# A change to a kernel

A Trainium2 kernel in raw Bass. Each change is traced through the code before it is run; then its result is given, and at the end why.

## The inputs

From the reference program:

~~~python
D_MODEL = 1024
BATCH = 1
SEQ = 256
DEPTH = 2
GRID_W = 64
CTX_LEN = 256
ROPE_THETA = 10000.0
NORM_EPS = 1e-6
NEG_INF = -1e30
BLOCK = 128
WINDOW = 128
A_HEADS = 8
A_KV_HEADS = 2
A_HEAD_DIM = 64
B_HEADS = 4
B_QK_DIM = 64
B_V_DIM = 2 * B_QK_DIM
A_Q_W = A_HEADS * A_HEAD_DIM
A_KV_W = A_KV_HEADS * A_HEAD_DIM
B_QK_W = B_HEADS * 2 * B_QK_DIM
B_V_W = B_HEADS * B_V_DIM
AB_Q_W = A_Q_W + B_QK_W
AB_IN_W = AB_Q_W + 2 * A_KV_W + B_QK_W + B_V_W
AB_OUT_W = A_Q_W + B_V_W
C_HEADS = 16
C_Q_LORA = 384
C_KV_LORA = 256
C_NOPE = 64
C_ROPE = 32
C_V = 64
C_IN_W = C_Q_LORA + C_KV_LORA + C_ROPE
C_OUT_W = C_HEADS * C_V
FFN_HIDDEN = ((8 * D_MODEL + 3 * 256 - 1) // (3 * 256)) * 256
N_EVEN = (DEPTH + 1) // 2
N_ODD = DEPTH // 2
F32 = jnp.float32
DEPTH_2 = 1
HGRN_HEADS = 4
HGRN_DK = 128
HGRN_DV = 128
HGRN_WIDTH = HGRN_HEADS * HGRN_DK
HGRN_CHUNK = 64
SGU_GROUPS = 4
SGU_CHUNK = 128
SGU_WIDTH = 512
SGU_GROUP_DIM = SGU_WIDTH // SGU_GROUPS
N_EXPERTS = 16
EXPERT_FF = 2048
def setup_inputs(seed=0):
    out = dict(first_inputs(seed))
    for name, value in second_inputs(seed + 1).items():
        if name != "x":
            out[name + "_2"] = value
    return out
def setup_inputs(seed=0):
    import zlib
    import numpy as np
    out = dict(_drawn_inputs(seed))
    spreads = {}
    factors = {'ab_sink': 8.0,
     'diff_lambda': 2.82,
     'diff_subln_g': 2.972,
     'mla_q_norm_g': 8.0,
     'mla_kv_norm_g': 3.647,
     'ctx_2': 6.524,
     'c_ctx_2': 8.0,
     'ada_b_2': 2.875,
     'norm_mix_w_2': 3.489,
     'norm_ffn_w_2': 3.742,
     'hgrn_lb_logits_2': 8.0,
     'hgrn_norm_w_2': 8.0,
     'sgu_norm_w_2': 6.056,
     'sgu_b_2': 6.521}
    for name, (base, spread) in spreads.items():
        noise = np.random.default_rng([zlib.crc32(name.encode()), seed]).standard_normal(out[name].shape)
        drawn = base * np.exp(spread * noise) if base else spread * noise
        out[name] = jnp.asarray(drawn.astype(out[name].dtype))
    for name, factor in factors.items():
        out[name] = (out[name] * factor).astype(out[name].dtype)
    return out
~~~

## The kernel

This version passes the check below. Parts that the changes do not touch are left out, as marked.

~~~python
import math
from contextlib import ExitStack
import concourse.bass as bass
import numpy as np
from concourse import mybir
ALU = mybir.AluOpType
ACT = mybir.ActivationFunctionType
F32 = mybir.dt.float32
U8 = mybir.dt.uint8
AX_X = mybir.AxisListType.X
P = 128
D = 1024
KD = D // P
TX = 256
T2 = 2 * TX
HALF = (slice(0, TX), slice(TX, T2))
# ... lines 17 to 23 left out
FFN = ((8 * D + 3 * 256 - 1) // (3 * 256)) * 256
# ... lines 25 to 31 left out
NE, EF, CAP = 16, 2048, 32
# ... lines 33 to 36 left out
BANKS = 8
TURN = 7
SMALL = 16 * 2
FT = {}
_at = 0
for _n, _w in (("ident", 128), ("ones", 128), ("eps", 1), ("perm_c", 128), ("cos_c", 256), ("sin_c", 256),
# ... lines 43 to 56 left out
def tables():
# ... lines 58 to 61 left out
    put("ident", np.eye(P, dtype=np.float32))
    put("ones", np.ones((P, P), np.float32))
    def rope(dim):
# ... lines 65 to 67 left out
        row = (t // GRID_W).astype(np.float32)[:, None] * inv
# ... lines 69 to 72 left out
        for half in (0, 2 * q):
            for i in range(q):
                perm[half + q + i, half + i] = -1.0
                perm[half + i, half + q + i] = 1.0
# ... lines 77 to 90 left out
    put("eps", np.full((P, 1), EPS, np.float32))
# ... lines 92 to 110 left out
        self.sem, self.planned = sem, 0
# ... lines 112 to 115 left out
def build(nc, A, tab_f, tab_m, vrows, out):
    es = ExitStack()
    with es:
        def sb(name, shape, dt=F32):
            return es.enter_context(nc.sbuf_tensor(name, shape, dt))
        def sem(name):
            return es.enter_context(nc.semaphore(name))
        ring = sb("ring", [P, SLOTS, SLOT])
        X = sb("X", [P, KD, T2])
        H = sb("H", [P, KD, T2])
        AR = sb("AR", [P, 15360])
        FTAB = sb("FTAB", [P, FT_W])
        MASK = sb("MASK", [P, MASK_W], U8)
        VEC = sb("VEC", [P, 3 * P])
        MOD = sb("MOD", [P, 3, 48, 2])
# ... lines 131 to 139 left out
        RTR = sb("RTR", [P, 72])
        RWA = sb("RWA", [P, KD, NE])
        LBIAS = sb("LBIAS", [P, 1])
        ps = es.enter_context(nc.psum_tensor("ps", [P, BANKS, 512], F32))
        def ft(name, n=None, p=P):
            o, w = FT[name]
            return FTAB[0:p, o:o + (n or w)]
        def vec(name, i=0, n=1):
            return VEC[:, VT[name] + i:VT[name] + i + n]
        ident, ones = ft("ident"), ft("ones")
# ... lines 150 to 161 left out
        bank_full = [sem(f"bank_full{i}") for i in range(BANKS)]
        bank_free = [sem(f"bank_free{i}") for i in range(BANKS)]
# ... lines 164 to 174 left out
        svr_ready = sem("svr_ready")
        sv_ready = sem("sv_ready")
        y_ready = sem("y_ready")
        aff_ready = sem("aff_ready")
        pick_ready = sem("pick_ready")
        ctx_loaded = sem("ctx_loaded")
        late_loaded = sem("late_loaded")
        exp_ready = sem("exp_ready")
        sel_ready = sem("sel_ready")
        amp_ready = sem("amp_ready")
        fw_loaded = sem("fw_loaded")
        square_ready = sem("square_ready")
        side_loaded = sem("side_loaded")
        gates_ready = sem("gates_ready")
        x_loaded = sem("x_loaded")
        fin_ready = sem("fin_ready")
        rwa_ready = sem("rwa_ready")
        lin_ready = sem("lin_ready")
        squares_ready = Signal(sem("squares_ready"))
        rstd_ready = Signal(sem("rstd_ready"))
        scaled_ready = Signal(sem("scaled_ready"))
        h_ready = Signal(sem("h_ready"))
        side = ("x", "ctx")
# ... lines 198 to 216 left out
        slot_of, after, last_in = [], [], [s - SLOTS for s in range(SLOTS)]
# ... lines 218 to 244 left out
        def ffn_jobs(l):
            w13, w2 = A["ffn_w13"][l], A["ffn_w2"][l]
            for i in range(KF // 2):
                def dst(half):
                    return lambda s: ring[:, s, :].rearrange("p (k g n) -> p k g n", k=KD, g=2)[:, :, half, :]
# ... lines 250 to 255 left out
        for i, (a, b) in enumerate(AB_COLS):
            job(("ab_in", i), rows(A["ab_w_in"][0], 0, D, a, b))
# ... lines 258 to 261 left out
        for i in range(2):
            job(("ab_out", i), rows(A["ab_w_out"][0], 0, D, i * 512, (i + 1) * 512))
# ... lines 264 to 267 left out
        job("mla_q", rows(mw, 0, D, 0, QL))
        job("mla_kv", rows(mw, 0, D, QL, QL + KVL + ROPE))
# ... lines 270 to 279 left out
        for i in range(2):
            job(("mla_out", i), rows(A["mla_w_out"][0], 0, D, i * 512, (i + 1) * 512))
        job("in2_ctx", rows(A["w_in_2"][0], 0, D, 512, 1024))
        ffn_jobs(1)
        for i in range(11):
            c = [512, 1024, 0, 1536, 2048, 2560, 3072, 3584, 4096, 4608, 5120][i]
            job(("in2", i), rows(A["w_in_2"][0], 0, D, c, c + 512))
        job("branch_a", rows(A["w_branch_a_2"][0], 0, 512, 0, D))
        job("branch_b", rows(A["w_branch_b_2"][0], 0, 512, 0, D))
        for i in range(2):
            job(("out2", i), rows(A["w_out_2"][0], 0, D, i * 512, (i + 1) * 512))
        for e in range(NE):
# ... lines 292 to 301 left out
            for i in range(4):
                w = A["expert_w_down_2"][0, e]
                if (e, i) == (NE - 1, 3):
                    job(("dn", e, i), *((lambda s, cc=cc: ring[:, s, cc * D:(cc + 1) * D],
# ... lines 306 to 313 left out
        place, takes = {}, [0] * BANKS
        owed = [0]
        def take(pe, key, fixed=False):
            b = BANKS - 1 if fixed else sum(n for n in takes[:TURN]) % TURN
            use = takes[b]
            takes[b] += 1
            place[key] = (b, use + 1)
            if use:
                pe.wait_ge(bank_free[b], use)
            return b
        def mm(out_, lhsT, rhs, start, stop, full=None):
            m = nc.tensor.matmul(out_, lhsT=lhsT, rhs=rhs, start=start, stop=stop)
            if full is not None:
                m.then_inc(bank_full[full], 1)
            elif owed[0]:
                m.then_inc(weights_used, 1)
                owed[0] -= 1
            return m
# ... lines 332 to 342 left out
        def used():
            owed[0] += 1
            assert owed[0] == 1
        def full_of(eng, key):
            b, use = place[key]
            eng.wait_ge(bank_full[b], use)
            return b
        def freed(eng, key):
            b, use = place[key]
            eng.wait_ge(bank_free[b], use)
        def pe_dense(pe, key, w, col, H_, T, K=KD, M=P, pre=None, between=None):
            b = take(pe, key)
            for k in range(K):
                if pre is not None:
                    pre.ready(pe, k)
                mm(ps[0:M, b, 0:T], w[:, k, col:col + M], H_[:, k, 0:T], k == 0, k == K - 1,
# ... lines 359 to 361 left out
        class Chain:
            def __init__(self, eng, own):
                self.eng, self.own, self.n = eng, own, 0
            def step(self, ins):
                self.n += 1
                ins.then_inc(self.own, 1)
                self.eng.wait_ge(self.own, self.n)
            def mark(self, ins, sig, value):
                s = sig.sem if isinstance(sig, Signal) else sig
                ins.then_inc(s, 1)
                self.eng.wait_ge(s, value)
            def free(self, ins, key):
                b, use = place[key]
                ins.then_inc(bank_free[b], 1)
                self.eng.wait_ge(bank_free[b], use)
        V = nc.vector
        S = nc.scalar
# ... lines 379 to 384 left out
        def pe_vectors(pe):
            pe.wait_ge(small_loaded, SMALL)
            for i in range(3):
                b = take(pe, ("vec", i))
                nc.tensor.transpose(ps[:, b, 0:P], VROW[:, i, :], ident).then_inc(bank_full[b], 1)
# ... lines 390 to 414 left out
        def act_lam(c):
            c.eng.wait_ge(lam_ready, 1)
            c.step(S.activation(LAM[:, 2:4], LAM[:, 0:2], ACT.Exp))
            S.activation(LB[:, 1:3, :], LB[:, 1:3, :], ACT.Exp).then_inc(lam_exp, 1)
        def dve_lam(c):
# ... lines 420 to 422 left out
            c.step(V.tensor_tensor(LB[:, 3, :], LB[:, 1, :], LB[:, 2, :], ALU.add))
            c.step(V.reciprocal(LB[:, 4, :], LB[:, 3, :]))
            c.step(V.tensor_tensor(LB[:, 0, :], LB[:, 1, :], LB[:, 4, :], ALU.mult))
            c.step(V.tensor_scalar(LB[:, 5, :], LB[:, 0, :], -1.0, 1.0, ALU.mult, ALU.add))
        ADA = ar(9728, 3, 512)
        def pe_ada_job(pe, l, n):
            g, i = n // 4, n % 4
            if i == 0:
                take(pe, ("ada", l, g), fixed=True)
            b = place[("ada", l, g)][0]
            w = weights(pe, ("ada", l, n)).rearrange("p (k n) -> p k n", k=2)
            for kk in range(2):
                k = 2 * i + kk
                for j in range(4):
                    mm(ps[32 * j:32 * j + 32, b, :], SC[:, k, l // 2, :], w[:, kk, j * 512:(j + 1) * 512],
                       k == 0, k == 7, b if k == 7 and j == 3 else None)
            used()
        def pe_ada_turn(pe, l, g):
            b = take(pe, ("adaT", l, g))
            freed(pe, ("ada", l, g))
            for i in range(4):
                m = nc.tensor.transpose(ps[:, b, i * P:(i + 1) * P], ADA[:, g, i * P:(i + 1) * P], ident)
# ... lines 445 to 453 left out
        def dve_mods(c, l, lo=0, hi=6):
            n = 8 * (hi - lo)
            bias = vec(f"ada_b{l}", 8 * lo, n).unsqueeze(2).broadcast_to([P, n, 2])
            c.step(V.tensor_tensor(MOD[:, l, 8 * lo:8 * hi, :], MOD[:, l, 8 * lo:8 * hi, :], bias, ALU.add))
            for w in range(2):
                if lo <= 3 * w + 1 < hi:
                    g = vec("norm_g", (l * 4 + 2 * w) * 8, 8) if l < 2 else vec(("norm_mix", "norm_ffn")[w], 0, 8)
                    c.step(V.scalar_tensor_tensor(out=AMP[:, l, w, :, :], in0=MOD[:, l, 24 * w + 8:24 * w + 16, :],
                                                  scalar=1.0, in1=g.unsqueeze(2).broadcast_to([P, 8, 2]),
                                                  op0=ALU.add, op1=ALU.mult))
# ... lines 464 to 490 left out
        def pe_load(pe, name, at, tcs, ready):
            for k in range(KD):
                b = take(pe, (name, k))
                for t in range(tcs):
                    if k == 0:
                        ready(pe, t)
                    m = nc.tensor.transpose(ps[:, b, t * P:(t + 1) * P], at(t, k), ident)
# ... lines 498 to 502 left out
        def act_squares(c, base, chunks, src, sq, wait):
            for k in range(chunks):
                wait(c.eng, k)
                c.mark(S.activation(sq(k), src(k), ACT.Square), squares_ready, base + k + 1)
        def pe_sums(pe, key, chunks, sq, T, wait):
            b = take(pe, key)
            for k in range(chunks):
                wait(pe, k)
                mm(ps[:, b, 0:T], ones, sq(k), k == 0, k == chunks - 1, b if k == chunks - 1 else None)
        def act_rstd(c, key, base, width, T, dst, sig=rstd_ready):
            b = full_of(c.eng, key)
            c.free(S.activation(dst, ps[:, b, 0:T], ACT.Ln, scale=1.0 / width, bias=ft("eps")), key)
            c.mark(S.activation(dst, dst, ACT.Exp, scale=-0.5), sig, base + 1)
        class Pre:
            def __init__(self, name, l, w, halves):
                self.name, self.l, self.w, self.halves, self.T = name, l, w, halves, TX * halves
                self.sq = squares_ready.plan(KD)
                self.rs = rstd_ready.plan(1)
# ... lines 521 to 524 left out
            def act(self, c, wait):
                act_squares(c, self.sq, KD, lambda k: X[:, k, 0:self.T], self.squares, wait)
                act_rstd(c, ("sum", self.name), self.rs, D, self.T, RS[:, 0:self.T])
                for k in range(KD):
                    for h in range(self.halves):
                        n = k * self.halves + h
                        t = slice(h * TX, (h + 1) * TX)
                        c.eng.wait_ge(scaled_ready.sem, self.sc + n + 1)
                        c.mark(S.activation(H[:, k, t], H[:, k, t], ACT.Identity,
                                              bias=MOD[:, self.l, 24 * self.w + k, h:h + 1]), h_ready, self.h + n + 1)
# ... lines 535 to 539 left out
            def dve(self, c):
                c.eng.wait_ge(rstd_ready.sem, self.rs + 1)
                for k in range(KD):
                    for h in range(self.halves):
                        t = slice(h * TX, (h + 1) * TX)
# ... lines 545 to 548 left out
        class PartPre:
# ... lines 550 to 556 left out
            def act_square(self, c, k):
                c.mark(S.activation(H[:, k, self.t], X[:, k, self.t], ACT.Square), part_squares[self.part], self.sq + k + 1)
            def act_rs(self, c):
                act_rstd(c, ("sum", self.name), self.rs, D, TX, RS[:, self.t], part_rstd[self.part])
            def act_shift(self, c, k):
                c.eng.wait_ge(part_scaled[self.part].sem, self.sc + k + 1)
                c.mark(S.activation(H[:, k, self.t], H[:, k, self.t], ACT.Identity,
                                    bias=MOD[:, self.l, 24 * self.w + k, self.part:self.part + 1]),
                       part_h[self.part], self.h + k + 1)
            def pe(self, pe):
                b = take(pe, ("sum", self.name))
                pe.wait_ge(part_sum[self.part].sem, self.sum + 1)
                mm(ps[:, b, 0:TX], ones, H[:, 0, self.t], True, True, b)
            def ready(self, pe, k):
                pe.wait_ge(part_h[self.part].sem, self.h + k + 1)
            def dve_fold(self, c, k):
                c.eng.wait_ge(part_squares[self.part].sem, self.sq + k + 1)
                ins = V.tensor_tensor(H[:, 0, self.t], H[:, 0, self.t], H[:, k, self.t], ALU.add)
# ... lines 575 to 582 left out
        class PartPost:
# ... lines 584 to 592 left out
            def act_chunk(self, c, k, last=True):
                b = full_of(c.eng, self.key(k))
                src = ps[:, b, self.t] if k < self.split else ps[:, b, 0:TX]
                c.mark(S.activation(self.SQ(k)[:, self.t], src, ACT.Square), part_squares[self.part], self.sq + k + 1)
                ins = S.activation(self.Y(k)[:, self.t], src, ACT.Copy, scale=GATE[:, self.l, self.w, k, self.part:self.part + 1])
                (c.free(ins, self.key(k)) if last else c.step(ins))
            def act_rs(self, c):
                act_rstd(c, ("sum", (self.name, self.part)), self.rs, D, TX, RS[:, self.t], part_rstd[self.part])
            def pe(self, pe):
                b = take(pe, ("sum", (self.name, self.part)))
                pe.wait_ge(part_sum[self.part].sem, self.sum + 1)
                mm(ps[:, b, 0:TX], ones, self.SQ(0)[:, self.t], True, True, b)
            def dve_fold(self, c, k):
                c.eng.wait_ge(part_squares[self.part].sem, self.sq + k + 1)
                ins = V.tensor_tensor(self.SQ(0)[:, self.t], self.SQ(0)[:, self.t], self.SQ(k)[:, self.t], ALU.add)
                (c.step(ins) if k < KD - 1 else c.mark(ins, part_sum[self.part], self.sum + 1))
            def dve_add(self, c, k):
                freed(c.eng, self.key(k))
                c.step(V.tensor_tensor(self.Y(k)[:, self.t], self.Y(k)[:, self.t], RS[:, self.t], ALU.mult))
                c.mark(V.tensor_tensor(X[:, k, self.t], X[:, k, self.t], self.Y(k)[:, self.t], ALU.add), part_x[self.part],
# ... lines 613 to 636 left out
        class Attention:
# ... lines 638 to 694 left out
            def act_exp(self, c, i):
# ... lines 696 to 700 left out
                for m in range(2):
                    b = place[("s", g.key, m)][0]
                    c.free(S.activation(PR[:, i % 2, m, 0:g.nk], ps[:, b, 0:g.nk], ACT.Exp, bias=st[:, 2 + m:3 + m],
                                        scale=g.scale, accum_out=st[:, 6 + m:7 + m]), ("s", g.key, m))
# ... lines 705 to 754 left out
        class Pairs:
# ... lines 756 to 819 left out
            def dve_gated(self, c, p, half, src):
                c.eng.wait_ge(silu_ready.sem, self.silu + 2 * p + half + 1)
# ... lines 822 to 824 left out
            def dve(self, c):
                last = len(self.at) - 1
# ... lines 827 to 1099 left out
        def dve_subln(c, i):
            h = step_of(i, 9)
            if h is not None:
                c.eng.wait_ge(rstd_ready.sem, sub_rs + h + 1)
# ... lines 1104 to 1310 left out
        def dve_mla_in(c):
            c.eng.wait_ge(rstd_ready.sem, lat_rs + 1)
# ... lines 1313 to 1316 left out
            c.eng.wait_ge(rstd_ready.sem, lat_rs + 2)
# ... lines 1318 to 1480 left out
        def pe_hgrn_scores(pe):
# ... lines 1482 to 1487 left out
            for n, s in enumerate(LEV):
                pe_beside(pe, beside(n))
                pe.wait_ge(qk_ready, n + 2)
                for jc in range(2):
                    b = take(pe, ("lev", n, jc))
                    ic = 1 - jc if s == P else jc
                    for h in range(HH):
                        mm(ps[:, b, h * P:(h + 1) * P], KES[n % 2][:, h, jc * P:(jc + 1) * P],
# ... lines 1496 to 1500 left out
            for g in range(2):
                b = take(pe, ("o2", g))
                for a in range(2):
                    h = 2 * g + a
                    o = ps[:, b, a * TX:(a + 1) * TX]
                    for jc in range(2):
                        mm(o, V2[:, jc, h * P:(h + 1) * P], score_t(jc)[:, h, :], jc == 0, False)
                    mm(o, STATE[:, 0, h, :], QES[0][:, h, :], False, False)
                    mm(o, STATE[:, 1, h, :], KES[0][:, h, :], False, True, b if a else None)
        def act_hgrn_scores(c):
            act_beside(c, BESIDE[0:2])
            for n in range(len(LEV)):
                for i, e in enumerate((EQ, EK)):
                    c.eng.wait_ge(diff_ready, 2 * n + i + 1)
                    c.mark(S.activation(e, e, ACT.Exp), decay_ready, 2 * n + i + 1)
                act_beside(c, beside(n))
            c.eng.wait_ge(qk_ready, len(LEV) + 1)
            for d in range(2):
                c.mark(S.activation((EQ, EK)[d], BC[d][:, :, 0:TX], ACT.Exp), decay_ready, 2 * len(LEV) + d + 1)
        def exponents(c, n, key):
            s = LEV[n]
            e = (EQ, EK)[key].rearrange("p h (n w) -> p h n w", w=2 * s)
            half = slice(0, s), slice(s, 2 * s)
            for d in range(2):
# ... lines 1525 to 1527 left out
                x = half[d] if key else half[1 - d]
# ... lines 1529 to 1573 left out
        SVW = BC[0][:, :, TX:T2]
# ... lines 1575 to 1588 left out
        def pe_square_sum(pe, k):
            b = place["sum", "pre2f"][0]
            pe.wait_ge(squares_ready.sem, pre2f.sq + k + 1)
            mm(ps[:, b, 0:TX], ones, pre2f.squares(k), k == 0, k == KD - 1, b if k == KD - 1 else None)
        def pe_gates(pe):
# ... lines 1594 to 1607 left out
            for g in range(4):
                m = nc.tensor.transpose(ps[:, b, g * P:(g + 1) * P], WS[:, g, :], ident)
            m.then_inc(bank_full[b], 1)
            b = take(pe, "lbias")
            for k in range(KD):
                mm(ps[0:NE, b, 0:1], RW[:, k, :], MOD[:, 2, 24 + k, 0:1], k == 0, k == KD - 1, b if k == KD - 1 else None)
            freed(pe, "wst")
            for t in range(2):
                pe.wait_ge(sv_ready, t + 1)
                b = take(pe, ("mix", t))
                for g in range(4):
                    mm(ps[:, b, g * P:(g + 1) * P], ft("ones", P, 1), SGB[0:1, g * P:(g + 1) * P], True, False)
                    mm(ps[:, b, g * P:(g + 1) * P], sv(t, g), WST[:, g, :], False, True,
# ... lines 1621 to 1633 left out
            for n in range(KD):
# ... lines 1635 to 1639 left out
                if n == 2:
                    take(pe, ("sum", "pre2f"), fixed=True)
                if n >= 2:
                    pe_square_sum(pe, n - 2)
        def act_gates(c):
            for g in range(2):
                freed(c.eng, ("o2", g))
                c.mark(S.activation(HSQ[:, g, :], O2[:, 2 * g:2 * g + 2, :].rearrange("p a t -> p (a t)"), ACT.Square),
# ... lines 1648 to 1660 left out
            c.step(S.activation(SGS[:, 0:8], SGS[:, 0:8], ACT.Ln, scale=1.0 / P, bias=ft("eps")))
            S.activation(SGS[:, 0:8], SGS[:, 0:8], ACT.Exp, scale=-0.5).then_inc(svr_ready, 1)
        def dve_gates(c):
            for g in range(2):
                c.eng.wait_ge(rstd_ready.sem, h_rs + g + 1)
# ... lines 1666 to 1672 left out
            for t in range(2):
                half = SVW[:, 2 * t:2 * t + 2, :]
                if t == 0:
                    c.eng.wait_ge(gates_ready, 2)
                c.step(V.tensor_tensor(YA[:, 2 * t:2 * t + 2, :], half, half, ALU.mult))
# ... lines 1678 to 1687 left out
            for t in range(2):
# ... lines 1689 to 1691 left out
                half = SVW[:, 2 * t:2 * t + 2, :]
                c.mark(V.tensor_tensor(half, half, SGN.rearrange("p (a t) -> p a t", a=2), ALU.mult), sv_ready, t + 1)
# ... lines 1694 to 1701 left out
            for n in range(KD):
                b = full_of(c.eng, ("yb", n))
                c.free(V.tensor_tensor(gate(8 + n), gate(8 + n), ps[:, b, 0:TX], ALU.mult), ("yb", n))
                c.mark(V.tensor_tensor(YA[:, n, :], YA[:, n, :], gate(8 + n), ALU.add), y_ready, n + 1)
            for k in range(KD):
                b = full_of(c.eng, ("y2", k))
                c.free(V.scalar_tensor_tensor(out=X[:, k, 0:TX], in0=ps[:, b, 0:TX], scalar=MOD[:, 2, 16 + k, 0:1],
                                              in1=X[:, k, 0:TX], op0=ALU.mult, op1=ALU.add), ("y2", k))
        HTOK = ar(0, 2, D)
# ... lines 1711 to 1713 left out
        YE = ar(9216, 4, D)
# ... lines 1715 to 1717 left out
        CNT = spent[:, 1344:1352]
# ... lines 1719 to 1721 left out
        FLAT = H[:].rearrange("p k t -> p (k t)")
        XT = FLAT[:, 0:2 * D].rearrange("p (t n) -> p t n", t=2)
        OUT = FLAT[:, 2 * D:4 * D].rearrange("p (t n) -> p t n", t=2)
        LAST_SG, LAST_YE, LAST_GF = (FTAB[:, FT["perm_c"][0] + a * TX:FT["perm_c"][0] + (a + 1) * TX] for a in range(3))
        GFR, FWR = X[:, 0:4, TX:T2], X[:, 4:8, TX:T2]
        AFF, RANK, RST = RTR[:, 0:32], RTR[:, 32:64], RTR[:, 64:72]
        aff3, rank3 = (a.rearrange("p (t e) -> p t e", t=2) for a in (AFF, RANK))
        def pe_xs(pe, g):
            pe.wait_ge(pick_ready, 1 if g == 0 else 2)
            for half in range(2):
                b = take(pe, ("xs", g, half))
                for k in range(4):
                    for t in range(2):
                        mm(ps[:, b, k * P:(k + 1) * P], HTOK[:, t, (2 * half + k // 2) * 256 + k % 2:(2 * half + k // 2 + 1) * 256:2],
                           PICK[:, t, g * P:(g + 1) * P], t == 0, t == 1, b if k == 3 and t == 1 else None)
        def act_xs(c, g):
            for half in range(2):
                b = full_of(c.eng, ("xs", g, half))
                c.free(S.activation(XS[g][:, 4 * half:4 * half + 4, :],
                                    ps[:, b, :].rearrange("p (k s) -> p k s", k=4), ACT.Copy), ("xs", g, half))
        def pe_route(pe, pre):
            b = take(pe, "logits")
            pe.wait_ge(rwa_ready, 1)
            for k in range(KD):
# ... lines 1746 to 1748 left out
                mm(ps[0:NE, b, 0:TX], RWA[:, k, :], X[:, k, 0:TX], k == 0, k == KD - 1, b if k == KD - 1 else None)
            def tokens(t, g):
                b = take(pe, ("htok", t, g))
                for k in range(4):
                    m = nc.tensor.transpose(ps[:, b, k * P:(k + 1) * P], H[:, 4 * g + k, t * P:(t + 1) * P], ident)
# ... lines 1754 to 1757 left out
            for t in range(2):
                m = nc.tensor.transpose(ps[:, b, t * NE:(t + 1) * NE], AFT[0:NE, t * P:(t + 1) * P], ident[0:NE, 0:NE])
# ... lines 1760 to 1762 left out
            for t in range(2):
                m = nc.tensor.transpose(ps[0:NE, b, t * P:(t + 1) * P], aff3[:, t, :], ident)
# ... lines 1765 to 1772 left out
            for t in range(2):
                m = nc.tensor.transpose(ps[:, b, t * NE:(t + 1) * NE], HIT[0:NE, t * P:(t + 1) * P], ident[0:NE, 0:NE])
# ... lines 1775 to 1777 left out
        def act_route(c, pre):
            def shift(k):
                c.eng.wait_ge(scaled_ready.sem, pre.sc + k + 1)
                c.mark(S.activation(H[:, k, 0:TX], H[:, k, 0:TX], ACT.Identity, scale=AMP[:, 2, 1, k, 0:1],
                                    bias=MOD[:, 2, 24 + k, 0:1]), h_ready,
                       pre.h + k + 1)
            act_squares(c, pre.sq, KD, lambda k: X[:, k, 0:TX], pre.squares, lambda e, k: freed(e, ("y2", k)))
            act_rstd(c, ("sum", "pre2f"), pre.rs, D, TX, RS[:, 0:TX])
# ... lines 1786 to 1788 left out
            S.activation(AFF, AFF, ACT.Exp).then_inc(exp_ready, 1)
# ... lines 1790 to 1796 left out
        def dve_route(c):
            b = full_of(c.eng, "logits")
            c.eng.wait_ge(rstd_ready.sem, pre2f.rs + 1)
            c.free(V.tensor_tensor(AFT[0:NE, :], ps[0:NE, b, 0:TX], RS[0:NE, 0:TX], ALU.mult), "logits")
            c.mark(V.tensor_scalar(AFT[0:NE, :], AFT[0:NE, :], LBIAS[0:NE, :], None, ALU.add), lin_ready, 1)
            b = full_of(c.eng, "rt")
            logits = ps[:, b, 0:2 * NE].rearrange("p (t e) -> p t e", t=2)
            c.step(V.reduce_max(RST[:, 0:2], logits, axis=AX_X))
            c.free(V.tensor_tensor(aff3, logits, RST[:, 0:2].unsqueeze(2).broadcast_to([P, 2, NE]), ALU.subtract), "rt")
            c.eng.wait_ge(exp_ready, 1)
            c.step(V.reduce_sum(RST[:, 2:4], aff3, axis=AX_X))
            c.step(V.reciprocal(RST[:, 4:6], RST[:, 2:4]))
            c.mark(V.tensor_tensor(aff3, aff3, RST[:, 4:6].unsqueeze(2).broadcast_to([P, 2, NE]), ALU.mult),
                   aff_ready, 1)
            c.step(V.memset(CNT[0:NE, :], 0.0))
            one = ft("ones", 1, NE).broadcast_to([NE, TX])
# ... lines 1813 to 1816 left out
            for i in range(4):
                c.step(V.max(TOP[0:NE, i, :], src))
                if i < 3:
                    low = TOP[0:NE, i, 7:8]
                    c.step(V.scalar_tensor_tensor(out=hit, in0=aff, scalar=low, in1=one, op0=ALU.is_ge, op1=ALU.mult,
                                                  accum_out=CNT[0:NE, i + 1:i + 2]))
# ... lines 1823 to 1825 left out
            c.step(V.tensor_tensor(at, ft("slot", 8, NE).unsqueeze(1).broadcast_to([NE, 4, 8]),
                                   CNT[0:NE, 0:4].unsqueeze(2).broadcast_to([NE, 4, 8]), ALU.add))
# ... lines 1828 to 1831 left out
            c.step(V.scalar_tensor_tensor(out=over, in0=aff, scalar=least, in1=one, op0=ALU.is_gt, op1=ALU.mult,
                                          accum_out=CNT[0:NE, 5:6]))
            c.step(V.tensor_scalar(CNT[0:NE, 6:7], CNT[0:NE, 5:6], -1.0, float(CAP), ALU.mult, ALU.add))
            c.step(V.tensor_scalar(even, aff, least, None, ALU.is_equal))
            c.step(V.tensor_tensor_scan(left, one, even, 0.0, ALU.mult, ALU.add))
            c.step(V.scalar_tensor_tensor(out=even, in0=left, scalar=CNT[0:NE, 6:7], in1=even, op0=ALU.is_le,
                                          op1=ALU.mult))
            c.step(V.tensor_tensor(over, over, even, ALU.add))
            c.step(V.tensor_tensor_scan(left, one, over, 0.0, ALU.mult, ALU.add))
# ... lines 1841 to 1844 left out
            for lo, hi in ((0, 4), (4, NE)):
                for t in range(2):
                    p3 = PICK[:, t, :].rearrange("p (e s) -> p e s", e=NE)[:, lo:hi, :]
                    ins = V.tensor_tensor(p3, ft("slot").unsqueeze(1).broadcast_to([P, hi - lo, CAP]),
# ... lines 1849 to 1851 left out
        def pe_aside(pe, e):
            if e == 0:
                for half in range(2):
                    b = take(pe, ("gf", half))
                    pe.wait_ge(amp_ready, half + 1)
                    mm(ps[:, b, :], ones, DIAG[:, 4 * half:4 * half + 4, :].rearrange("p k n -> p (k n)"), True, True, b)
            if 1 <= e <= 3:
                pe_xs(pe, e)
            if e == 2:
                pe.wait_ge(pick_ready, 3)
                for h in range(2):
                    b = take(pe, ("sgt", h))
                    for a in range(2):
                        for t in range(2):
                            g = 2 * h + a
                            m = nc.tensor.transpose(ps[:, b, a * TX + t * P:a * TX + (t + 1) * P],
                                                    PICKG[:, t, g * P:(g + 1) * P], ident)
                    m.then_inc(bank_full[b], 1)
            if e in (1, 3):
                t = e // 2
                for g in range(2):
                    b = take(pe, ("xt", t, g))
                    for k in range(4):
                        m = nc.tensor.transpose(ps[:, b, k * P:(k + 1) * P], X[:, 4 * g + k, t * P:(t + 1) * P], ident)
                    m.then_inc(bank_full[b], 1)
        def act_aside(c, e):
            if 1 <= e <= 3:
                act_xs(c, e)
            if e == 2:
                for h in range(2):
                    b = full_of(c.eng, ("sgt", h))
                    if h:
                        for j in range(4):
                            c.step(S.activation(LAST_SG[32 * j:32 * j + 32, :], ps[96:P, b, TX:T2], ACT.Copy))
                    c.free(S.activation(SGT[:, 2 * h:2 * h + 2, :], ps[:, b, :].rearrange("p (a t) -> p a t", a=2), ACT.Copy),
                           ("sgt", h))
            if e in (1, 3):
                t = e // 2
                for g in range(2):
                    b = full_of(c.eng, ("xt", t, g))
                    c.free(S.activation(XT[:, t, g * 512:(g + 1) * 512], ps[:, b, :], ACT.Copy), ("xt", t, g))
# ... lines 1893 to 1898 left out
        def dve_first_expert(c):
            for half in range(2):
                ins = V.tensor_tensor(DIAG[:, 4 * half:4 * half + 4, :], ident.unsqueeze(1).broadcast_to([P, 4, P]),
                                      MOD[:, 2, 40 + 4 * half:44 + 4 * half, 0:1].broadcast_to([P, 4, P]), ALU.mult)
                c.mark(ins, amp_ready, half + 1)
            for half in range(2):
                b = full_of(c.eng, ("gf", half))
                c.free(V.tensor_copy(GFR[:, 2 * half:2 * half + 2, :], ps[:, b, :].rearrange("p (a n) -> p a n", a=2)),
                       ("gf", half))
            for j in range(4):
                r = slice(32 * j, 32 * j + 32)
                c.step(V.tensor_copy(LAST_GF[r, :], GFR[r, j, :]))
        COMBINE = (4, 8, 12, 15)
        def pe_combine(pe, g):
            n = COMBINE[g]
            freed(pe, ("ye", n - 1))
            r = slice(0, 32 * (n - 4 * g))
            for t in range(2):
                for h in range(2):
                    b = take(pe, ("comb", g, t, h))
                    mm(ps[:, b, :], SGT[r, g, t * P:(t + 1) * P], YE[r, g, h * 512:(h + 1) * 512], True, True, b)
        def dve_combine(c, g):
            for t in range(2):
                for h in range(2):
# ... lines 1923 to 1928 stand in the diff
                    b = take(pe, (name, e))
                    if half == 0:
                        for h in range(2):
                            freed(pe, ("xs", e // 4, h))
                    for i in range(4):
                        w = gate_up(pe, e, 4 * half + i)
                        for kk in range(2):
                            k = 2 * i + kk
                            for t in range(4):
                                mm(ps[32 * t:32 * t + 32, b, :], XS[e // 4][:, k, e % 4 * CAP:(e % 4 + 1) * CAP],
                                   w(kk, t), k == 0, k == 7, b if k == 7 and t == 3 else None)
                        used()
                if 1 <= e <= 3:
                    pe_aside(pe, e)
                elif e in COMBINE:
                    pe_combine(pe, COMBINE.index(e))
                b = take(pe, ("ht", e))
                freed(pe, ("hu", e))
                for i in range(4):
                    m = nc.tensor.transpose(ps[:, b, i * P:(i + 1) * P], HS[:, i::4], ident)
# ... lines 1949 to 1954 stand in the diff
                    w = w.rearrange("p (k n) -> p k n", k=4)
                    for cc in range(4):
                        if last:
                            pe.wait_ge(last_loaded[cc], 16)
                        for t in range(4):
                            mm(ps[32 * t:32 * t + 32, b, 0:TX], HT[:, cc, 32 * i:32 * i + 32],
                               w[:, cc, t * TX:(t + 1) * TX], i + cc == 0, i + cc == 6,
                               b if i + cc == 6 and t == 3 else None)
                    if e + 1 < NE or i < 3:
# ... lines 1964 to 1975 stand in the diff
                if e:
                    full_of(c.eng, ("ht", e - 1))
                c.free(S.activation(GT, ps[:, b, :], ACT.Silu), ("hg", e))
                if 1 <= e <= 3:
                    act_aside(c, e)
                b = full_of(c.eng, ("ht", e))
                if e:
                    full_of(c.eng, ("ye", e - 1))
                c.free(S.activation(HT.rearrange("p a b -> p (a b)"), ps[:, b, :], ACT.Copy), ("ht", e))
        def dve_experts(c):
            for e in range(NE):
# ... lines 1987 to 1995 left out
                elif e in COMBINE:
                    if e == COMBINE[0]:
                        for t in range(2):
                            for g in range(2):
                                freed(c.eng, ("xt", t, g))
                    dve_combine(c, COMBINE.index(e))
                b = full_of(c.eng, ("ye", e))
                if e == NE - 1:
                    c.free(V.tensor_tensor(LAST_YE, ps[:, b, 0:TX], LAST_GF, ALU.mult), ("ye", e))
                    continue
                g, q = e // 4, e % 4
                for t in range(4):
                    ins = V.tensor_tensor(YE[32 * q:32 * q + 32, g, t * TX:(t + 1) * TX], ps[32 * t:32 * t + 32, b, 0:TX],
                                          GFR[32 * t:32 * t + 32, t, :], ALU.mult)
                    if t < 3:
                        c.step(ins)
# ... lines 2012 to 2040 stand in the diff
        y_at = [ar(0, KD, T2), ar(4096, KD, T2)]
        post0a = [PartPost("y0", 0, 0, p, lambda k: y_at[0][:, k, :], lambda k: y_at[1][:, k, :]) for p in range(2)]
        pre0f = [PartPre("pre0f", 0, 1, p) for p in range(2)]
        yf = ar(11264, KD, T2)
        def block_sums(at):
            return [[ar(at + 1536 * q + 512 * a, 4, P) for a in range(3)] for q in range(2)]
        pairs0 = Pairs(0, 2, TX, H, HID, block_sums(12288),
                       [ring[:, held_slot, 1024 * a:1024 * (a + 1)].rearrange("p (k t) -> p k t", k=4) for a in range(4)],
# ... lines 2049 to 2052 left out
        lat_rs, krope, qrope = rstd_ready.plan(2), roped.plan(1), roped.plan(4)
# ... lines 2054 to 2063 left out
        h_sq, h_rs, og_o = squares_ready.plan(2), rstd_ready.plan(2), o_ready.plan(4)
        pre2f = Pre("pre2f", 2, 1, 1)
        fin_rs = rstd_ready.plan(2)
# ... lines 2067 to 2072 left out
        XIN = ar(0, 4, D)
# ... lines 2074 to 2115 left out
        def _(sp):
            sp.dma_start(VROW, vrows).then_inc(small_loaded, 16)
            sp.dma_start(FTAB[:, 0:FT_FIRST], tab_f[:, 0:FT_FIRST]).then_inc(small_loaded, 16)
            for i, w in enumerate(("x", "ctx")):
                sp.dma_start(XIN[:, 2 * i:2 * i + 2, :], A[w][0].rearrange("(t p) n -> p t n", p=P)
                             ).then_inc(x_loaded, 16)
            for j, dmas in enumerate(jobs):
                s = slot_of[j]
                if j == 4:
                    sp.dma_start(FTAB[:, FT_FIRST:FT_W], tab_f[:, FT_FIRST:FT_W]).then_inc(tables_loaded, 16)
                if after[j] >= 0:
                    sp.wait_ge(weights_used, after[j] + 1)
                if s == SLOTS:
                    freed(sp, ("ya", KD - 1))
                if s == SLOTS + 1:
                    sp.wait_ge(y_ready, KD)
                for n, (dst, src) in enumerate(dmas):
# ... lines 2133 to 2139 stand in the diff
        def _(pool):
            pool.dma_start(LV.rearrange("p a b -> p (a b)"), A["diff_lambda"].rearrange("l a b -> l (a b)")
                           .broadcast_to([P, 256])).then_inc(side_loaded, 16)
            pool.dma_start(SINK[:], A["ab_sink"][0:1, :].broadcast_to([P, AH])).then_inc(side_loaded, 16)
            pool.dma_start(MASKF, tab_m).then_inc(side_loaded, 16)
            pool.wait_ge(roped.sem, qrope + 4)
            for t in range(4):
                for g in range(2):
                    freed(pool, ("vm", t, g))
# ... lines 2149 to 2151 left out
            pool.dma_start(C2C, c2[P:TX, 640:D]).then_inc(ctx_loaded, 16)
# ... lines 2153 to 2158 left out
            pool.wait_ge(rstd_ready.sem, pre2f.rs + 1)
# ... lines 2160 to 2162 left out
            pool.dma_start(FWR, A["final_norm_w_2"].rearrange("(o a n) -> o a n", o=1, a=4).broadcast_to([P, 4, TX])
# ... lines 2164 to 2220 left out
def kernel(**inputs):
# ... lines 2222 to 2235 left out
    out = nc.dram_tensor("out_0", (1, TX, D), F32, kind="ExternalOutput").ap()
# ... lines 2237 to 2239 left out
~~~

## The check

Each version is built for the chip and then run in the instruction-level simulator with its race detector on. The run must end, and the outputs must be finite and agree with the reference within bounds. A version can fail by a data race, a semaphore race, a deadlock, NaN or inf, wrong values, a read of memory that it has not written, or a refusal by the build. The simulator fills memory that was never written with NaN and refuses most reads of bytes that still belong to an earlier tile.

## Change 1, to the kernel above

~~~diff
--- before.py
+++ after.py
@@ -1923,6 +1923,12 @@
                     b = full_of(c.eng, ("comb", g, t, h))
                     xt = XT[:, t, h * 512:(h + 1) * 512]
                     c.free(V.tensor_tensor(xt, xt, ps[:, b, :], ALU.add), ("comb", g, t, h))
+        def pe_rows(pe):
+            for t in range(2):
+                for h in range(2):
+                    freed(pe, ("comb", len(COMBINE) - 1, t, h))
+                    b = take(pe, ("last", t, h))
+                    mm(ps[:, b, :], ident, XT[:, t, h * 512:(h + 1) * 512], True, False)
         def pe_experts(pe):
             for e in range(NE):
                 for half, name in enumerate(("hg", "hu")):
@@ -1949,6 +1955,8 @@
                 m.then_inc(bank_full[b], 1)
                 freed(pe, ("ht", e))
                 b = take(pe, ("ye", e))
+                if e == NE - 1:
+                    pe_rows(pe)
                 for i in range(4):
                     last = (e, i) == (NE - 1, 3)
                     w = ring[:, slot_of[job_at["dn", e, i]], :] if last else weights(pe, ("dn", e, i))
@@ -1964,12 +1972,16 @@
                         used()
                 if e == 0:
                     pe_aside(pe, e)
-            freed(pe, ("ye", NE - 1))
             for t in range(2):
-                for j in range(4):
-                    b = take(pe, ("last", t, j))
-                    r = slice(32 * j, 32 * j + 32)
-                    mm(ps[:, b, 0:TX], LAST_SG[r, t * P:(t + 1) * P], LAST_YE[r, :], True, True, b)
+                for h in range(2):
+                    for a in range(2):
+                        j = 2 * h + a
+                        r = slice(32 * j, 32 * j + 32)
+                        b = place["last", t, h][0]
+                        if (t, j) == (0, 0):
+                            freed(pe, ("ye", NE - 1))
+                        mm(ps[:, b, a * TX:(a + 1) * TX], LAST_SG[r, t * P:(t + 1) * P], LAST_YE[r, :], False, a == 1,
+                           b if a else None)
         def act_experts(c):
             for e in range(NE):
                 b = full_of(c.eng, ("hg", e))
@@ -2012,29 +2024,35 @@
                     else:
                         c.free(ins, ("ye", e))
         def act_final(c):
+            def square(t, h):
+                b = full_of(c.eng, ("last", t, h))
+                c.step(S.activation(OUT[:, t, h * 512:(h + 1) * 512], ps[:, b, :], ACT.Square,
+                                    accum_out=RST[:, 2 * t + h:2 * t + h + 1]))
             for t in range(2):
-                if t == 0:
-                    freed(c.eng, ("last", 0, 3))
-                    c.step(S.activation(OUT[:, 0, :], XT[:, 0, :], ACT.Square, accum_out=RST[:, 0:1]))
+                square(t, 0)
+                if t:
+                    c.eng.wait_ge(square_ready, 1)
                 else:
-                    c.eng.wait_ge(square_ready, 1)
-                c.step(S.activation(RST[:, 2 + t:3 + t], RST[:, t:t + 1], ACT.Ln, scale=1.0 / D, bias=ft("eps")))
-                c.mark(S.activation(RST[:, 4 + t:5 + t], RST[:, 2 + t:3 + t], ACT.Exp, scale=-0.5), rstd_ready, fin_rs + t + 1)
+                    square(t, 1)
+                c.step(S.activation(RST[:, 4 + t:5 + t], RST[:, 2 * t:2 * t + 1], ACT.Identity, bias=RST[:, 2 * t + 1:2 * t + 2]))
+                c.step(S.activation(RST[:, 4 + t:5 + t], RST[:, 4 + t:5 + t], ACT.Ln, scale=1.0 / D, bias=ft("eps")))
+                c.mark(S.activation(RST[:, 6 + t:7 + t], RST[:, 4 + t:5 + t], ACT.Exp, scale=-0.5), rstd_ready, fin_rs + t + 1)
         def dve_final(c):
-            for t in range(2):
-                for j in range(4):
-                    b = full_of(c.eng, ("last", t, j))
-                    xt = XT[:, t, j * TX:(j + 1) * TX]
-                    c.free(V.tensor_tensor(xt, xt, ps[:, b, 0:TX], ALU.add), ("last", t, j))
-            c.mark(V.scalar_tensor_tensor(out=OUT[:, 1, :], in0=XT[:, 1, :], scalar=1.0, in1=XT[:, 1, :], op0=ALU.mult,
-                                          op1=ALU.mult, accum_out=RST[:, 1:2]), square_ready, 1)
+            b = full_of(c.eng, ("last", 1, 1))
+            half = OUT[:, 1, 512:D]
+            c.step(V.tensor_copy(half, ps[:, b, :]))
+            c.mark(V.scalar_tensor_tensor(out=half, in0=half, scalar=1.0, in1=half, op0=ALU.mult, op1=ALU.mult,
+                                          accum_out=RST[:, 3:4]), square_ready, 1)
             c.eng.wait_ge(fw_loaded, 16)
             for t in range(2):
                 c.eng.wait_ge(rstd_ready.sem, fin_rs + t + 1)
-                c.mark(V.scalar_tensor_tensor(out=OUT[:, t, :].rearrange("p (a n) -> p a n", a=4),
-                                              in0=XT[:, t, :].rearrange("p (a n) -> p a n", a=4),
-                                              scalar=RST[:, 4 + t:5 + t], in1=FWR, op0=ALU.mult, op1=ALU.mult),
-                       fin_ready, t + 1)
+                for h in range(2):
+                    b = place["last", t, h][0]
+                    ins = V.scalar_tensor_tensor(out=OUT[:, t, h * 512:(h + 1) * 512].rearrange("p (a n) -> p a n", a=2),
+                                                 in0=ps[:, b, :].rearrange("p (a n) -> p a n", a=2),
+                                                 scalar=RST[:, 6 + t:7 + t], in1=FWR[:, 2 * h:2 * h + 2, :], op0=ALU.mult,
+                                                 op1=ALU.mult)
+                    c.mark(ins, fin_ready, 2 * t + h + 1)
         pre0a = Pre("pre0a", 0, 0, 2)
         sub_sq, sub_rs, sub_o = squares_ready.plan(4), rstd_ready.plan(4), o_ready.plan(4)
         attn0 = Attention(ab_groups, lambda i, u: AB_TURNED[i % 2][:, u, :, :], pe_ab_beside, act_subln, dve_ab_beside)
@@ -2133,7 +2151,7 @@
                     done = last_loaded[n] if j == len(jobs) - 1 else slot_loaded[s]
                     sp.dma_start(dst(s), src).then_inc(done, 16)
             for t in range(2):
-                sp.wait_ge(fin_ready, t + 1)
+                sp.wait_ge(fin_ready, 2 * t + 2)
                 sp.dma_start(out[0, t * P:(t + 1) * P, :], OUT[:, t, :]).then_inc(out_written, 16)
             sp.wait_ge(out_written, 32)
         @block.gpsimd
~~~

### Trace

1. The diff, hunk by hunk.
- Hunk 1 adds `pe_rows`: four banks under keys `("last", t, h)`, each opened by `mm(ps[:, b, :], ident, XT[...], True, False)`, after `freed` on `("comb", 3, t, h)`.
- Hunk 2 calls `pe_rows` for `e == 15`, right after `take(pe, ("ye", e))`.
- Hunk 3 moves `freed(pe, ("ye", 15))` into the loop. The last matmuls now use `start=False` and go into column halves `a * TX` of those banks. `bank_full` rises only at `a == 1`.
- Hunk 4 has `act_final` square from PSUM into `OUT` with sums in `RST[:, 0:3]`. `dve_final` handles `("last", 1, 1)` with its sum in `RST[:, 3:4]` and scales from PSUM into `OUT`. `fin_ready` now counts to 4, and the "last" banks are never freed.
- Hunk 5 makes SP wait for `fin_ready >= 2 * t + 2`.

2. Bank rotation. `take` gives `sum(takes[:7]) % 7`. With n the count at `("hg", 15)`, the takes are hg n, hu n+1, comb n+2 to n+5 (`15 in COMBINE`, g = 3), ht n+6, ye n+7, last n+8 to n+11. Modulo 7, ye shares hg's bank, `("last",0,0)` takes hu's bank, and `(0,1)`, `(1,0)`, `(1,1)` take the banks of comb `(0,0)`, `(0,1)`, `(1,0)`. Does any take wait on a release that needs a later PE instruction? `freed(pe, ("hu", e))` has already passed. The comb banks are released by `dve_combine`, which stands before `full_of(c.eng, ("ye", e))` in `dve_experts` and needs only comb matmuls issued earlier. The four "last" banks differ from ye's bank, offset 0. No cycle forms, and no take after these is printed, so the missing `c.free` blocks nothing printed.

3. `XT` reads in `pe_rows`. The last writer of `XT[:, t, h*512:(h+1)*512]` is `c.free(V.tensor_tensor(xt, xt, ps..., ALU.add), ("comb", g, t, h))`, and `freed(pe, ("comb", 3, t, h))` waits on exactly that increment. The operands are fp32 SBUF tensors with an output of 512 columns, one bank, the same form as `mm(ps[:, b, :], ones, DIAG...)`. That wait orders the read.

4. Accumulation flags. The identity matmul has `start=True` and writes all 128 partitions by 512 columns, so every written-bit in the bank is set. The ye matmuls in between use a different bank. The later `start=False` matmuls therefore add. For j = 0, `stop` is False on columns 0:256; for j = 1, `stop` is True on 256:512. The Trainium skill, "PSUM — Partial Sum Buffer", states that the last-matmul flag has no observable effect. Columns map as before: bank `(t, h)` half a is `XT` columns `h*512 + a*256 = j*256`. The arithmetic matches the old add.

5. Two row tiles into one bank. For t = 0, h = 0 the loop issues:
- a = 0, j = 0: `LAST_SG[0:32]`, `LAST_YE[0:32]`, output `ps[:, b, 0:256]`.
- a = 1, j = 1: `LAST_SG[32:64]`, `LAST_YE[32:64]`, output `ps[:, b, 256:512]`, same `b = place["last", t, h][0]`.

For h = 1 the pair is rows 64:96 and 96:128, again in one bank, and t = 1 repeats both pairs. The contraction is 32 partitions, starting at 0, 32, 64 or 96. The Trainium skill, "TensorE: Matmul & The Clock Gate", states that the row tile follows the operands' start partition and that matmuls in distinct row groups run concurrently, starting about 4 ns apart. Both outputs cover all 128 partitions, hence all four quadrants of bank b.

What orders the pair? The only wait in the loop is `freed(pe, ("ye", NE - 1))` at `(t, j) == (0, 0)`, which comes before the first matmul. The a = 0 matmul has `full=None`; at most it carries an owed `weights_used` increment, and no PE wait follows it. Before the change, each j did its own `take(pe, ("last", t, j))`, so consecutive row tiles landed in different banks. The Trainium skill, "PSUM — Partial Sum Buffer", states that different row tiles cannot access one bank at the same time, that software must synchronise them, and that such writes raise the collision error at 4 or more columns; disjoint columns do not help. Here each write is 256 columns, back to back, with queue order only. This is a PSUM bank conflict, present in all four banks on every schedule, first at t = 0, h = 0.

6. ScalarE and VectorE on the "last" banks.
- ScalarE reads `(0,0)`, `(0,1)`, `(1,0)`, each after `full_of` and each closed by `c.step`.
- VectorE reads `(1,1)` after `full_of`, a bank ScalarE never reads.
- VectorE's scaling reads of `(0,h)` follow `rstd_ready >= fin_rs + 1`, marked after `square(0,0)` and `square(0,1)` completed. ScalarE may then be in `square(1,0)`, another bank.
- Reads of `(1,h)` follow `fin_rs + 2`, which comes after `square(1,0)`.

`dve_final` has no `full_of` for three banks, but the `rstd_ready` chain carries ScalarE's waits. No two engines meet in a bank.

7. `RST` and `OUT`. For t = 0 the sums are in columns 0 and 1, the total and log in column 4, the result in column 6. For t = 1 ScalarE writes column 2 and VectorE writes column 3 with `square_ready` 1, which ScalarE awaits before the Identity reads `RST[:, 2:3]` with bias `RST[:, 3:4]`; the total goes to column 5 and the result to column 7. `RST` is `RTR[:, 64:72]`, 8 columns, so index 7 is in range. ScalarE's scrap squares in `OUT[:, t, ...]` precede VectorE's final writes through `rstd_ready`, and VectorE's `half` is chained by `c.step` and `c.mark`. `FWR[:, 2h:2h+2, :]` has shape [128, 2, 256], matching the rearranged bank, and only `in0` is in PSUM. Indices and shapes agree.

8. `fin_ready` and removed waits. The marks give 1, 2, 3, 4, each awaited by VectorE itself. SP waits for 2 and then 4, which are reached only after both halves of that t are written. The dropped `freed(c.eng, ("last", 0, 3))` guarded a ScalarE read of `XT` that no longer exists. `LAST_YE` stays guarded, since the moved `freed` precedes its first read. The call sites of `act_final` and `dve_final` are left out.

9. Weighing. Rotation, counts, flags and the ScalarE/VectorE hand-offs close on printed lines. The one open fault is step 5: adjacent 32-row matmuls from different row tiles write the same bank and quadrants with no semaphore between them. No printed line closes it. A refusal at build over the flags or the tiles is possible but is not shown by the printed lines. The forecast is a PSUM bank conflict at the first pair, j = 0 and j = 1 in bank `("last", 0, 0)`.

Verdict before the run: it fails with a data race (chance of passing: 22 in 100).

### Result

The version failed with a data race.

~~~text
PsumBankConflict: PSUM bank conflict (core 0): PE WRITE(ps) and the earlier PE WRITE(ps) both use PSUM bank 6, partitions 0-31, and nothing orders them: the earlier instruction is PE instruction #6145 and engine PE is only synchronized with PE instructions through #6144. PSUM collision: two Tensor Engine matmuls from different row tiles (stationary operands at SBUF partitions 0 and 32, tiling mode 32x128) write the same PSUM bank quadrant (partitions 0-127 and 0-127) without ordering. The PE array runs different row tiles of one tiling mode concurrently; on trn2 this is NRT error 1004 (PSUM_COLLISION) at 4 or more fp32 columns per matmul and silently wrong sums at 1-2 columns.
Prior Instruction I-7930 :  PE Matmult wait:S[bank_free5]>=127 out=[dt.float32@ps_set+3072:[[4096, 128], [1, 256]]] in=[dt.float32@FTAB_set+513:[[2081, 32], [1, 256]], dt.float32@FTAB_set+257:[[2081, 32], [1, 128]]] start_tensor_calc=False stop_tensor_calc=False tile_size=(32, 128) tile_position=(0, 0) 
Current Instruction I-7931 :  PE Matmult out=[dt.float32@ps_set+3328:[[4096, 128], [1, 256]]] in=[dt.float32@FTAB_set+67105:[[2081, 32], [1, 256]], dt.float32@FTAB_set+66849:[[2081, 32], [1, 128]]] start_tensor_calc=False stop_tensor_calc=True tile_size=(32, 128) tile_position=(32, 0)  update:S[bank_full6]++1
~~~

## Trying a fix

Step 5 already found this. The message's I-7930 and I-7931 are its j = 0 and j = 1 matmuls at tile positions (0, 0) and (32, 0), both in bank 6; S[bank_free5]>=127 is the earlier `freed` on ye. One repair is a completion wait between each bank's two writes.

~~~diff
--- before.py
+++ after.py
@@ -1981,6 +1981,9 @@
                         if (t, j) == (0, 0):
                             freed(pe, ("ye", NE - 1))
-                        mm(ps[:, b, a * TX:(a + 1) * TX], LAST_SG[r, t * P:(t + 1) * P], LAST_YE[r, :], False, a == 1,
-                           b if a else None)
+                        m = mm(ps[:, b, a * TX:(a + 1) * TX], LAST_SG[r, t * P:(t + 1) * P], LAST_YE[r, :], False, a == 1,
+                               b if a else None)
+                        if a == 0:
+                            m.then_inc(bank_free[b], 1)
+                            freed(pe, ("last", t, h))
         def act_experts(c):
             for e in range(NE):
~~~

Each a = 0 matmul now raises its bank's `bank_free` on completion, and PE awaits that count before a = 1. `take` already awaited every earlier release, so the count is exact and no older wait can race with it; no printed line takes these banks again. The owed `weights_used` increment is spent before this loop. The remaining risk is a second fault behind this one, in the accumulation flags, in the chain through `rstd_ready` or in left-out lines. Chance of passing: 85 in 100.

The patched version passed the check.

The run confirms the added order and the counts: the sums add, each `bank_free` count is met, and nothing behind the conflict shows; the patched version was not run on a chip. The patch cures the fault and keeps the two matmuls in one bank. It gives up the overlap of j = 0 with j = 1 and of j = 2 with j = 3, and adds four PE waits.

## Why change 1 failed

The rule comes from the message and from the PSUM page cited in step 5, which agree: matmuls from different row tiles of one tiling mode may run concurrently, so they need order between them before both write one bank quadrant, even in disjoint columns. Before the change, `take(pe, ("last", t, j))` gave consecutive row tiles different banks.

A chip would be harmed: at 256 columns per matmul, both sources give error 1004 on trn2 (not run on a chip).

The trace in hindsight. Step 5 decided it. Step 2's rotation is confirmed for the step from ye to `("last", 0, 0)`: the wait on `bank_free5` puts ye in bank 5, and ye+1 is bank 6. The first result settles step 9's doubt: the build did not refuse the flags or the tiles. Step 2's "no take after these" and step 8's call sites rested on left-out lines. The failing run stopped before the code of steps 6 and 7 and the `fin_ready` counts of step 8. The patched version ran them to the end, and the check found no race, no deadlock and no wrong value there; it also bears out step 4's account of the flags.

To carry over. When several matmuls write one quadrant of a PSUM bank, in whatever columns, check the start partition of each matmul's operands. Matmuls from different row tiles of one tiling mode need separate banks, or separate quadrants of the bank, or a wait for the earlier one's completion or an explicit drain between them; queue order and disjoint columns do not suffice.
